# A change to a kernel

A Trainium2 kernel in raw Bass. Each change is traced through the code before it is run; then its result is given, and at the end why.

## The inputs

From the reference program:

~~~python
D_MODEL = 1024
BATCH = 1
SEQ = 128
DEPTH = 1
DEC_BATCH = 1
DEC_SEQ = 512
PAST_LEN = 128
GRID_W = 64
EPS = 1e-6
POOL_WIDTH = 256
POOL_GROUPS = 4
POOL_WINDOWS = (2, 4, 8, 16)
HYENA_WIDTH = 256
HYENA_BANDS = 16
HYENA_EMB = 1 + 2 * HYENA_BANDS
HYENA_FFN = 64
SCONV_WIDTH = 256
NA_HEADS = 8
NA_HEAD_DIM = 64
NA_WIDTH = NA_HEADS * NA_HEAD_DIM
NA_ROWS = 8
NA_COLS = 16
QBLK_COLS = 16
KBLK_COLS = 32
CTX_QBLK = 128
N_BRANCH = 4
IN_WIDTH = POOL_WIDTH + 3 * HYENA_WIDTH + 3 * SCONV_WIDTH + 3 * NA_WIDTH
MOE_GROUPS = 4
MOE_EXPERTS_PER_GROUP = 8
MOE_TOP_K = 2
MOE_D_FF = 256
kernel_name = 'hybrid_dit_step'
~~~

The reference program's inputs, by name, type and shape:

~~~text
x_prompt: float32 [1, 128, 1024]
x_sample: float32 [1, 512, 1024]
cache_k: float32 [1, 1, 128, 8, 64]
cache_v: float32 [1, 1, 128, 8, 64]
c: float32 [1, 1024]
c_ctx: float32 [1024]
w_ada: float32 [1, 1024, 6144]
b_ada: float32 [1, 6144]
norm_mix: float32 [1, 1024]
w_in: float32 [1, 1024, 3328]
w_gate: float32 [1, 1024, 4096]
b_gate: float32 [1, 4096]
pool_w: float32 [1, 4, 64, 64]
pool_scale: float32 [1, 256]
hyena_conv: float32 [1, 3, 768]
hyena_f1: float32 [1, 33, 64]
hyena_fb1: float32 [1, 64]
hyena_f2: float32 [1, 64, 64]
hyena_fb2: float32 [1, 64]
hyena_f3: float32 [1, 64, 256]
hyena_freq: float32 [1, 64]
hyena_decay: float32 [1, 256]
hyena_bias: float32 [1, 256]
sconv_w: float32 [1, 3, 256]
na_rpb: float32 [1, 8, 15, 31]
w_br_a: float32 [1, 256, 1024]
w_br_b: float32 [1, 256, 1024]
w_br_c: float32 [1, 256, 1024]
w_br_d: float32 [1, 512, 1024]
w_out: float32 [1, 1024, 1024]
norm_ffn: float32 [1, 1024]
w_route_group: float32 [1, 1024, 4]
b_route_group: float32 [1, 4]
w_route_exp: float32 [1, 4, 1024, 8]
b_route_exp: float32 [1, 4, 8]
w_e_gate: float32 [1, 4, 8, 1024, 256]
w_e_up: float32 [1, 4, 8, 1024, 256]
w_e_down: float32 [1, 4, 8, 256, 1024]
norm_final: float32 [1024]
~~~

## The kernel

This version passes the check below. Parts that the changes do not touch are left out, as marked.

~~~python
from contextlib import ExitStack
import numpy as np
import concourse.bass as bass
from concourse import mybir
F32 = mybir.dt.float32
U32 = mybir.dt.uint32
I32 = mybir.dt.int32
ALU = mybir.AluOpType
ACT = mybir.ActivationFunctionType
AX = mybir.AxisListType
P = 128
D = 1024
KD = D // P
TC, TL = 128, 512
T = TC + TL
NT = T // P
# ... lines 17 to 19 left out
EXPERTS = NG * NE
# ... lines 21 to 26 left out
WPAD = LPAD + TL + PAD
NBL, NBC = 3 * TL // 4, 3 * TC // 4
HL = TL // 2
# ... lines 30 to 36 left out
TAB = 640
CHUNK = [[(64, 128, 1), (0, 64, 4)], [(0, 128, 1), (128, 128, 2)], [(0, 128, 2), (128, 128, 3)],
         [(0, 128, 3), (128, 64, 5)]]
CAP = 64
HD2 = D // 2
BLOCKS = -(-T // CAP)
LIST = BLOCKS * CAP
NPAIR = 2 * T
# ... lines 45 to 51 stand in the diff
RANKS = list(range(EARLY))
for _i in range(PAIRED // 2):
    RANKS += [LONE + 2 * _i, LONE + 2 * _i + 1]
    RANKS += [(_double if _double and _n < 2 else _single).pop(0) for _n in range(min(EVERY - 2, len(_double) + len(_single)))]
RANKS += _single
assert sorted(RANKS) == list(range(EXPERTS))
BLOCK = []
for _pos, _rank in enumerate(RANKS):
    if _rank < LONE:
        BLOCK += [((_pos,), b) for b in range(2 if EARLY <= _rank < EARLY + WIDE else 1)]
    elif (_rank - LONE) % 2 == 0:
        BLOCK += [((_pos, _pos + 1), 0)]
# ... lines 64 to 69 stand in the diff
V_CHUNKS = (11, 12)
CHUNK_OF = {at // P + i: c for c, at in enumerate(CHUNKS) if c < 11 for i in range(2)}
SLOT = {t: n % 8 for n, t in enumerate([2, 3, 4, 5, 6, 7, 8, 9, 10, 11, 12, 13, 0, 1])}
BRANCHES = [(0, 0, 2), (2, 2, 2), (1, 1, 2), (3, 3, 4)]
PAIRS = [4, 6, 8, 10, 12, 0, 14, 16, 18, 20]
HALF = T // 2
# ... lines 76 to 79 left out
    at, out = 0, {}
# ... lines 81 to 85 left out
CB = layout([("ident", P), ("ones", P), ("before", P), ("negdist", NT), ("gid", NG),
# ... lines 87 to 91 left out
def constants():
    f = np.float32
    blob = np.zeros((P, CB["_"][1]), f)
    def put(name, v):
        blob[:v.shape[0], CB[name][0]:CB[name][1]] = v
# ... lines 97 to 108 left out
    win = np.array([[2, 8], [4, 16]])[i // 64]
# ... lines 110 to 123 left out
    put("place", np.tile(np.arange(2 * CAP), (P, 1)))
# ... lines 125 to 141 left out
    half = turn[None, :] * (np.arange(HL) + 0.5)[:, None]
# ... lines 143 to 150 left out
    dft = np.concatenate([fl.reshape(2, P, 2 * NBL).transpose(1, 0, 2).reshape(P, -1), fc,
# ... lines 152 to 160 left out
    lists = np.full((EXPERTS, LIST), 2.0 * NPAIR, f)
    def window(block, pieces):
        q = QC * block + i[:, None] % QC
        first = np.clip(q - 8, 0, GRID_W - 16)
# ... lines 165 to 171 stand in the diff
    s += [("ada", 1), ("adaT", 0), ("ada", 2), ("adaT", 1), ("adaT", 2), ("ada", 3), ("adaT", 3)]
    s += [("p", 2), ("f1",), ("p", 3), ("f2",)] + pair(4) + [("f3", 0), ("f3", 1)]
    s += pair(6) + [("nrm",)] + pair(8) + pair(10) + [("uT", 0), ("uT", 1)] + pair(12) + pair(0)
    s += [("v", 0), ("v", 1)] + [("dft", k) for k in range(4)] + [("v", t) for t in range(2, NT)]
# ... lines 176 to 253 left out
RING, HELD = 4, 2
SLOTF = 2048
# ... lines 256 to 273 left out
def build(nc, I, O):
    with ExitStack() as ctx:
        def sb(name, n, parts=P, dt=F32):
            return ctx.enter_context(nc.sbuf_tensor(name, [parts, n], dt))
        def sem(name):
            return ctx.enter_context(nc.semaphore(name))
        cb = sb("constants", CB["_"][1])
# ... lines 281 to 290 left out
        RR = sb("ring_region", (RING + HELD) * SLOTF)
        RY = sb("mixer_region", 6 * T)
        RQ = sb("qkv_region", 12 * T)
        RP = sb("padded_region", 8 * WPAD)
        RD = sb("dft_region", 8 * NBL + 2 * NBC + 6 * TL + 2 * TC)
        RB = sb("bias_region", 1792)
        RH = sb("hyena_region", 8800)
        def c_(name, parts=P):
            return cb[0:parts, CB[name][0]:CB[name][1]]
        def v_(name):
            return colv[:, CV[name][0]:CV[name][1]]
        ident = c_("ident")
        hT = RA[:, :].rearrange("p (k t) -> p k t", k=KD)
        ring = [RR[:, SLOTF * s:SLOTF * (s + 1)] for s in range(RING + HELD)]
# ... lines 305 to 311 left out
        x1 = RQ[:, 4 * T:12 * T].rearrange("p (t d) -> p t d", t=NT)
# ... lines 313 to 348 left out
        hb = 6 * TAB
# ... lines 350 to 365 left out
        pwb = ctx.enter_context(nc.sbuf_tensor("pool_w_blocks", [P, 2, P], F32))
# ... lines 367 to 375 left out
        b0 = 504
        def take(n):
            nonlocal b0
            b0 += n
            return RP[:, b0 - n:b0]
# ... lines 381 to 396 left out
        idx = [RB[:, EXPERTS * b:EXPERTS * (b + 1)] for b in range(2)]
# ... lines 398 to 404 left out
        idx_pair = RB[:, 608:608 + PAIRED // 2]
        perm = RB[0:EXPERTS, 736:768]
# ... lines 407 to 419 left out
        fin_n = RH[:, 2 * D:3 * D]
        mod_latent, mod_more = RH[:, 3 * D:3 * D + HD2], RH[:, 3 * D + HD2:4 * D]
        mod_of = [RH[:, HD2 * i:HD2 * (i + 1)] for i in range(2)]
        signed = take(2 * NT)
# ... lines 424 to 429 stand in the diff
        Tx = [[(held[:, quarter * i:quarter * (i + 1)] if i < 3 else T4s[late]).rearrange("p (k t) -> p k t", k=KD // 2)
               for i in range(4)] for late in range(2)]
        Sx = [[x[:, 512 * i:512 * (i + 1)].rearrange("p (k m) -> p k m", k=KD // 2) for i in range(3)]
              for x in (RQ[:, 2432:2432 + 1536], RP[:, 0:1536])]
        kept = [[x[:, HALF * i:HALF * (i + 1)] for i in range(2)] for x in (RQ[:, 3968:3968 + 640], RP[:, 3840:3840 + 640])]
# ... lines 435 to 468 left out
        pair_ps = [ctx.enter_context(nc.psum_tensor(f"pair{i}", [P, 1024], F32)) for i in range(4)]
        raw_d = nc.dram_tensor("mod_sums", [64, P], F32, kind="Internal").ap()
        rows_d = nc.dram_tensor("mod_rows", [64, P], F32, kind="Internal").ap()
        hid_d = nc.dram_tensor("h2_pairs", [NPAIR, D], F32, kind="Internal").ap()
        out_d = nc.dram_tensor("moe_pairs", [NPAIR, D], F32, kind="Internal").ap()
# ... lines 474 to 487 stand in the diff
            sem(n) for n in ("rows_out", "rows_in", "list_init", "list_out", "places_done", "perm_done"))
        rpb_out, cond_in, ada_summed = sem("rpb_out"), sem("cond_in"), sem("modulation_summed")
        win_in, val_out, val_in = sem("window_in"), sem("values_out"), sem("values_in")
        h2_out = [sem(f"h2_out{i}") for i in range(2)]
# ... lines 492 to 506 stand in the diff
        def computed(eng, step):
# ... lines 508 to 512 left out
        def loaded(eng, name):
            slot, nth, _ = PLACE[name]
            eng.wait_ge(ring_full[slot], 16 * nth)
            return ring[slot]
        class Own:
            def __init__(self, eng, s):
                self.eng, self.s, self.n = eng, s, 0
            def put(self, ins):
                self.n += 1
                ins.then_inc(self.s, 1)
            def wait(self):
                self.eng.wait_ge(self.s, self.n)
            def link(self, ins):
                self.put(ins)
                self.wait()
        wsets = [(RR[:, 8192:12288], RQ[:, 0:D], RQ[:, D:2 * D]),
# ... lines 529 to 540 stand in the diff
        xgT = [RP[:, 1920 + HD2 * i:1920 + HD2 * (i + 1)].rearrange("p (k h b) -> p k h b", k=4, h=2)
               for i in range(2)]
        yg = [RP[:, 3 * D + HD2 * i:3 * D + HD2 * (i + 1)] for i in range(BUFS)]
        w_full = [sem(f"expert_weights{i}") for i in range(SETS)]
        wd_full = [sem(f"expert_second_weights{i}") for i in range(SETS)]
        xg_full = [sem(f"gathered{i}") for i in range(BUFS)]
        y_sent = [sem(f"scattered{i}") for i in range(BUFS)]
        xT_full, xT_free, gu_full, gu_free, dn_full, dn_free, sil_done, ht_full, ht_free, ids_ready = (
# ... lines 549 to 555 stand in the diff
        g_input_sums, g_weight_sums, g_kept, gate_mixed, gate_ready = (
            sem(n) for n in ("gate_input_sums", "gate_weight_sums", "gate_product_kept", "gates_mixed", "gates_ready"))
        flags_counted, further_turned = sem("further_counted"), sem("further_listed")
        FC_PS, FL_PS = pair_ps[2][:, 2 * P:3 * P], pair_ps[2][:, HD2 + 2 * P:HD2 + 3 * P]
# ... lines 560 to 566 stand in the diff
        weights_ready, mod_made, further_weighed = (
            sem(n) for n in ("pair_weights_ready", "row_modulation", "further_weights_ready"))
# ... lines 569 to 574 stand in the diff
            eng.wait_ge(list_ready, 1)
            return eng.value_load(ovi[0:1, 2 * NOV:2 * NOV + 1].bitcast(I32), min_val=0, max_val=NOV)
        @block.sync
        def _(sp):
            w_in, w_gate, w_out, w_ada = I["w_in"][0], I["w_gate"][0], I["w_out"][0], I["w_ada"][0]
            sp.dma_start(cb[:, 0:P], I["blob"][:, 0:P]).then_inc(ident_in, 16)
            sp.dma_start(cb[:, P:], I["blob"][:, P:]).then_inc(blob_in, 16)
            sp.dma_start(xrow[:, 0, :], I["x_prompt"][0]).then_inc(x_in, 16)
            sp.dma_start(xrow[:, 1:NT, :], I["x_sample"][0].rearrange("(t p) d -> p t d", p=P)).then_inc(x_in, 16)
            for name, _ in LOADS:
                at_slot, _, reader = PLACE[name]
# ... lines 586 to 594 left out
                else:
# ... lines 596 to 599 left out
                    else:
                        src, at = w_gate, D * BRANCHES[name[1]][1] + CW_ * name[2]
                    sp.dma_start(slot.rearrange("p (k n) -> p k n", k=KD),
                                 src[:, at:at + CW_].rearrange("(k p) n -> p k n", p=P)
                                 ).then_inc(landed, 16)
# ... lines 605 to 610 stand in the diff
            def load_one(dst, src, e, done):
                sp.dma_start(dst, src[e] if isinstance(e, int) else
                             src[bass.ds(e, 1)].rearrange("a p k n -> (a p) k n")).then_inc(done, 16)
            def load_up(e, s, done):
                load_one(wsets[s][0][:, 0], wg, e, done)
                load_one(wsets[s][0][:, 1], wu, e, done)
            def load_down(e, s, done):
                for f in range(2):
                    src = wd[e][:, f, :] if isinstance(e, int) else wd[bass.ds(e, 1)].rearrange("a p k n -> (a p) k n")[:, f, :]
                    sp.dma_start(wsets[s][2][f], src).then_inc(done, 16)
            def load_expert(e, s):
                load_up(e, s, w_full[s])
                load_down(e, s, wd_full[s])
            def early_expert(pos):
                return sp.value_load(lead_ids[0:1, pos:pos + 1].bitcast(I32), min_val=0, max_val=EXPERTS - 1)
            def expert_at(pos):
                return sp.value_load(expert_ids[0:1, pos:pos + 1].bitcast(I32), min_val=0, max_val=EXPERTS - 1)
            sp.wait_ge(lead_ready, 1)
# ... lines 629 to 642 stand in the diff
                sp.wait_ge(gu_full, END[pos - SETS] + 1)
                load_up(e, pos % SETS, w_full[pos % SETS])
                if pos > SETS:
                    sp.wait_ge(dn_full, END[pos - 1 - SETS] + 1)
                    load_down(before, (pos - 1) % SETS, wd_full[(pos - 1) % SETS])
# ... lines 648 to 653 stand in the diff
                with sp.Fori(0, n) as i:
                    sp.wait_ge(dn_full, NBLK + i)
# ... lines 656 to 666 stand in the diff
                sp.dma_start(dst, x1[:, t, :]).then_inc(y_out, 16)
            sp.wait_ge(y_out, 16 * NT)
            sp.wait_ge(kv_out, 32)
        @block.gpsimd
        def _(pool):
            own = Own(pool, pool_own)
            own.put(pool.memset(vrows[0], 0.0))
            own.put(pool.memset(pwb[:], 0.0))
            pool.wait_ge(pool_own, 2)
            for name, src in (("b_ada", I["b_ada"][0].rearrange("(r c) -> r c", c=P)),
# ... lines 677 to 684 left out
                pool.dma_start(vrows[0][a:b, :], src).then_inc(vecs_in, 16)
            for name in ("fb1", "fb2", "freq"):
                a, b = CV[name]
                pool.dma_start(vrows[0][a:b, 0:64], I["hyena_" + name]).then_inc(vecs_in, 16)
            computed(pool, ("adaT", 1))
            pool.dma_start(zt, I["z"]).then_inc(filt_in, 16)
            pool.dma_start(f1s, I["hyena_f1"][0]).then_inc(filt_in, 16)
            pool.dma_start(f2s, I["hyena_f2"][0]).then_inc(filt_in, 16)
            pool.dma_start(f3s, I["hyena_f3"][0]).then_inc(filt_in, 16)
# ... lines 694 to 700 stand in the diff
            pool.dma_start(list_d.rearrange("(e t) a -> e (t a)", e=EXPERTS), I["lists"]).then_inc(list_init, 16)
            pool.dma_start(weight_d.rearrange("(e t) a -> e (t a)", e=EXPERTS), I["lists"]).then_inc(list_init, 16)
            pool.dma_start(rpb_d, bass.AP(I["rpb"].tensor, RPB_PAD + RPB_C // 2 - 8,
# ... lines 704 to 707 left out
            pool.dma_start(RW[0], I["win"]).then_inc(win_in, 16)
# ... lines 709 to 779 left out
            def router_weights():
# ... lines 781 to 786 left out
                pool.dma_start(rbias[:, NG:36], I["b_route_exp"][0].rearrange("g e -> (g e)").partition_broadcast(P)
                               ).then_inc(route_in, 16)
            for b in range(1, 4):
# ... lines 790 to 792 left out
                for dj in range(KD):
                    drained(pool, ("br", b, dj))
                    pool.tensor_tensor(merged[:, dj, :], merged[:, dj, :], gtmp, ALU.add).then_inc(merged_add, 1)
            for t in range(NT):
                k = 0 if t == 0 else 1
# ... lines 798 to 810 stand in the diff
                pool.indirect_dma_start(xg[b], None, hid_rows, bass.IndirectOffsetOnAxis(ap=idx_ap, axis=0),
                                        bounds_check=2 * NPAIR - 1, oob_is_err=False).then_inc(xg_full[b], 16)
            def scatter(b, idx_ap):
                pool.indirect_dma_start(out_rows, bass.IndirectOffsetOnAxis(ap=idx_ap, axis=0), yg[b], None,
                                        bounds_check=2 * NPAIR - 1, oob_is_err=False).then_inc(y_sent[b], 16)
            def rows_of(n):
                at, b = BLOCK[n]
                if len(at) == 2:
                    j = (at[0] - FIRST) // EVERY
                    return idx_pair.bitcast(U32)[:, j:j + 1]
                return idx[b].bitcast(U32)[:, at[0]:at[0] + 1]
            drained(pool, ("perm",))
            pool.wait_ge(h2_out[0], 32 * 3)
# ... lines 824 to 845 stand in the diff
                for i in range(2 * NT):
                    pool.indirect_dma_start(weight_d, bass.IndirectOffsetOnAxis(ap=slotu[:, i:i + 1].bitcast(U32), axis=0),
                                            signed[:, i:i + 1], None).then_inc(list_out, 16)
                pool.wait_ge(list_out, 64 * NT)
                with pool.Fori(0, n) as i:
# ... lines 851 to 859 left out
                    gather(0, idxo[:, 1:2].bitcast(U32))
                    pool.wait_ge(dn_free, i + (NBLK + 1))
# ... lines 862 to 868 stand in the diff
            act.dma_start(vrows[1][0:8, :], I["c_ctx"].rearrange("(r c) -> r c", c=P)).then_inc(cond_in, 16)
            act.dma_start(vrows[1][8:16, :], I["c"][0].rearrange("(r c) -> r c", c=P)).then_inc(cond_in, 16)
            def squares():
                act.wait_ge(blob_in, 16)
                act.wait_ge(x_in, 32)
# ... lines 874 to 876 left out
                own.wait()
                act.activation(rms, ssq, ACT.Sqrt, bias=c_("eps"), scale=1.0 / D).then_inc(rms_done, 1)
# ... lines 879 to 892 left out
            for st in STEPS:
# ... lines 894 to 916 left out
                elif k in ("f1", "f2"):
                    n = 0 if k == "f1" else 1
# ... lines 919 to 925 stand in the diff
                elif k == "p":
# ... lines 927 to 988 left out
                elif k == "part":
                    _, c, h = st
# ... lines 991 to 1023 left out
                elif k == "ob":
                    t = st[1]
                    act.wait_ge(x1_done, 2 * t + 2)
                    own.link(act.activation(junk[:, HD2:D], x1[:, t, HD2:D], ACT.Square, accum_out=ssq[:, t:t + 1]))
                    act.activation(rms[:, t:t + 1], ssq[:, t:t + 1], ACT.Sqrt, bias=ssq_part[:, t:t + 1], scale=1.0 / D
                                   ).then_inc(ssq2_done, 1)
                elif k in ("ha", "hb"):
                    t, k0 = st[1], 4 * int(k == "hb")
                    computed(act, st)
                    if t >= 2 and k0 == 0:
# ... lines 1034 to 1039 stand in the diff
                    act.activation(r5[4], r5[3], ACT.Exp).then_inc(gexp_out, 1)
            def turned(n, u):
# ... lines 1042 to 1044 left out
                act.activation(xgT[u].rearrange("p k h b -> p (k h b)"), MX[u], ACT.Copy).then_inc(xT_free, 1)
            def silu(n, u):
                act.wait_ge(gu_full, n + 1)
                if not isinstance(n, int) or n >= 2:
                    act.wait_ge(gu_free, n - 1)
# ... lines 1050 to 1066 left out
        def _(dve):
            own = Own(dve, dve_own)
            link, put = own.link, own.put
            ts, tt, stt = dve.tensor_scalar, dve.tensor_tensor, dve.scalar_tensor_tensor
# ... lines 1071 to 1128 left out
            def pool_mixer(j):
# ... lines 1130 to 1134 left out
                half = slice(64, P)
# ... lines 1136 to 1206 left out
            def route(t):
# ... lines 1208 to 1255 left out
            def lists(t):
# ... lines 1257 to 1436 left out
            for st in STEPS:
# ... lines 1438 to 1564 left out
                elif k in ("oa", "ob"):
                    t, h = st[1], int(k == "ob")
                    kind, half = min(t, 1), slice(HD2 * h, HD2 * (h + 1))
# ... lines 1568 to 1646 left out
                    put(ts(idx_pair.bitcast(U32), ps(st)[:, 2 * EXPERTS:2 * EXPERTS + PAIRED // 2], 2.0, c_("half"),
                           ALU.mult, ALU.add))
                    for b in range(2):
                        ins = ts(idx[b].bitcast(U32), ps(st)[:, EXPERTS * b:EXPERTS * (b + 1)], 2.0, c_("half"),
                                 ALU.mult, ALU.add)
# ... lines 1652 to 1681 left out
            dve.wait_ge(h2_done, NT)
            for h in range(2):
                at, half = slice(CAP * h, CAP * (h + 1)), slice(HD2 * h, HD2 * (h + 1))
# ... lines 1685 to 1690 stand in the diff
                link(stt(cnt[0:32, 1:2], FC_PS[0:32, 0:1], -2.0, opening, ALU.add, ALU.add))
# ... lines 1692 to 1713 left out
            def hidden_turned(n, u):
                dve.wait_ge(ht_full, n + 1)
                if not isinstance(n, int) or n >= 2:
                    dve.wait_ge(dn_full, n - 1)
                dve.tensor_copy(hidT[u], MH[u][:, 0:P]).then_inc(ht_free, 1)
            def result(n, b, u, sent, col):
                stt(mod_of[u], mod_more, wprompt[:, col:col + 1], mod_latent, ALU.mult, ALU.add).then_inc(mod_made, 1)
                dve.wait_ge(mod_made, n + 1)
                dve.wait_ge(dn_full, n + 1)
                if not isinstance(sent, int) or sent:
                    dve.wait_ge(y_sent[b], sent)
                stt(yg[b], MD[u], wsize[:, col:col + 1], mod_of[u], ALU.mult, ALU.mult).then_inc(dn_free, 1)
            def result_of(n):
# ... lines 1727 to 1732 stand in the diff
                    spread_weights()
# ... lines 1734 to 1740 left out
                elif n == LATE - 2:
# ... lines 1742 to 1747 stand in the diff
                with dve.Fori(0, n) as i:
                    dve.wait_ge(ov_idx_in, i * 64 + 64)
                    ts(idxo[:, 1:2].bitcast(U32), idxo[:, 0:1], 2.0, c_("half_"), ALU.mult, ALU.add
                       ).then_inc(ov_idx_ready, 1)
                    hidden(i + NBLK, 0)
                    hidden_turned(i + NBLK, 0)
                    stt(wsize[:, ROWCOLS:ROWCOLS + 1], wfurther, -1.0, wfurther, ALU.mult, ALU.max).then_inc(further_weighed, 1)
# ... lines 1755 to 1768 stand in the diff
                    link(dve.reciprocal(rstd[:, t:t + 1], rms[:, t:t + 1]))
                    stt(x1[:, t, :], x1[:, t, :], rstd[:, t:t + 1], fin_n, ALU.mult, ALU.mult).then_inc(fin_done, 1)
        @block.tensor
        def _(pe):
# ... lines 1773 to 1799 left out
            def project(t, first, last):
                w = loaded(pe, ("win", CHUNK_OF[t])).rearrange("p (k n) -> p k n", k=KD)
                at = P * t - CHUNKS[CHUNK_OF[t]]
                for kt in range(first, last):
                    if t == 2:
# ... lines 1805 to 1810 stand in the diff
                    if kt % 2 == 0:
                        w = loaded(pe, ("wout", kt // 2)).rearrange("p (k n) -> p k n", k=2)
                    if t == 0 and half == 0:
# ... lines 1814 to 1819 stand in the diff
                a, j = HD * (h % 2), h // 2
# ... lines 1821 to 1835 left out
            for n, st in enumerate(STEPS):
# ... lines 1837 to 1842 stand in the diff
                    ins = turn(p_[:, 0:16], vrows[1][0:16, :], 16)
                elif k == "vec":
                    pe.wait_ge(blob_in, 16)
                    pe.wait_ge(vecs_in, 16 * 11)
# ... lines 1847 to 1853 stand in the diff
                    ins = wide(p_, f2s, sn[:, 2, :], True, True, 64)
                elif k == "f3":
                    pe.wait_ge(sin_out, 2)
# ... lines 1857 to 1921 left out
                elif k == "idft":
# ... lines 1923 to 1927 left out
                    for i in range(6):
                        at = 512 * (i // 3)
                        ins = mm(p_[:, at:at + NR], ysp[:, i, P * c:P * (c + 1)], IL[:, i, 0:NR],
# ... lines 1931 to 1937 stand in the diff
                    for h, name in enumerate(loads_of(st)):
# ... lines 1939 to 1946 left out
                elif k == "ckT":
                    pe.wait_ge(cache_in, 32)
# ... lines 1949 to 2035 left out
                elif k in ("oa", "ob"):
                    t, half = st[1], int(k == "ob")
                    ins = out_half(t, half, BEGUN if t and not half else 0, KD)
                elif k in ("ha", "hb"):
                    t, half = st[1], int(k == "hb")
# ... lines 2041 to 2096 left out
                elif k == "perm":
                    drained(pe, ("blocks",))
                    ins = into_order(p_)
# ... lines 2100 to 2105 stand in the diff
                mm(FC_PS[0:1, 8:9], cnt[0:32, 0:1], c_("ones")[0:32, 0:1], start=True, stop=True).then_inc(flags_counted, 1)
# ... lines 2107 to 2171 left out
            def up_of(n):
                at = BLOCK[n][0]
                if len(at) == 1:
                    pos = at[0]
# ... lines 2176 to 2180 left out
            def down_of(n):
                at = BLOCK[n][0]
                if len(at) == 1:
                    pos = at[0]
# ... lines 2185 to 2215 left out
            with pe.If(n > 0):
                with pe.Fori(0, n) as i:
                    turn_x(i + NBLK, 0, 0, i * 16 + 16 * (USES[0] + 1), i + NBLK)
# ... lines 2219 to 2224 stand in the diff
        "hyena_freq", "hyena_decay", "hyena_bias", "sconv_w", "w_br_a", "w_br_b", "w_br_c", "w_br_d", "w_out",
        "norm_ffn", "w_route_group", "b_route_group", "w_route_exp", "b_route_exp", "w_e_gate", "w_e_up", "w_e_down",
        "norm_final"]
# ... lines 2228 to 2246 left out
~~~

## The check

Each version is built for the chip and then run in the instruction-level simulator with its race detector on. The run must end, and the outputs must be finite and agree with the reference within bounds. A version can fail by a data race, a semaphore race, a deadlock, NaN or inf, wrong values, a read of memory that it has not written, or a refusal by the build. The simulator fills memory that was never written with NaN and refuses most reads of bytes that still belong to an earlier tile.

## Change 1, to the kernel above

~~~diff
--- before.py
+++ after.py
@@ -45,7 +45,7 @@
 NOV = 20
 EARLY, WIDE, PAIRED = 4, 6, 12
 LONE = EXPERTS - PAIRED
-EARLY_FROM = 12
+EARLY_FROM = 15
 HALFCAP = CAP // 2
 FIRST, EVERY = EARLY, 5
 _double, _single = list(range(EARLY, EARLY + WIDE)), list(range(EARLY + WIDE, LONE))
@@ -64,6 +64,7 @@
 NBLK = len(BLOCK)
 END = {pos: n for n, (at, b) in enumerate(BLOCK) for pos in at}
 LATE = 4
+KEPT = 2
 W0 = 384
 CW_ = 256
 CHUNKS = [256, 512, 768, 1024, 1280, 1536, 0, 1792, 2048, 2304, 2560, 2816, 3072]
@@ -165,7 +166,7 @@
         k = np.concatenate([np.tile(at + np.arange(n), GR) for at, n in pieces])[None, :]
         return np.where((k >= first) & (k < first + 16), 0.0, NEG)
     win = np.concatenate([window(1, PIECES[1:3]), window(0, PIECES[0:2]), window(3, PIECES[3:5])], 1).astype(f)
-    return {"blob": blob, "dft": dft, "z": z, "lists": lists, "win": win}
+    return {"blob": blob, "dft": dft, "z": z, "lists": lists, "win": win, "zero": np.zeros((1, D), f)}
 HALVES = {n: (4 + i // 2, i % 2) for i, n in enumerate([0, 1, 2, 3, 4, 5, 6, 7, 8, 10, 12, 14, 16, 18, 21, 22])}
 def make_steps():
     s = [("cond",), ("vec",), ("ada", 0)] + [("xT", t) for t in range(NT)]
@@ -424,6 +425,10 @@
         ROWCOLS = 2 * EXPERTS + PAIRED // 2
         wsize, wprompt = take(ROWCOLS + 1), take(ROWCOLS + 1)
         wfurther = take(1)
+        tok, tok_second, tok_in = take(KEPT), take(KEPT), take(KEPT * NT).rearrange("p (t i) -> p t i", i=KEPT)
+        assert b0 <= 1920
+        hot = [[RQ[:, 2048 + P * t:2048 + P * (t + 1)] for t in range(4)] + [RP[:, 8 * T:8 * T + P]],
+               [RH[:, 8192 + P * t:8192 + P * (t + 1)] for t in range(4)] + [RB[:, 128:256]]]
         held = RR[:, RING * SLOTF:(RING + HELD) * SLOTF]
         quarter = KD // 2 * HALF
         T4s = [RQ[:, 1152:1152 + quarter], RP[:, 2560:2560 + quarter]]
@@ -474,14 +479,15 @@
         rpb_d = nc.dram_tensor("rpb_by_column", [HEADS * RPB_R, QC, 2 * QC], F32, kind="Internal").ap()
         val_d = nc.dram_tensor("latent_values", [TL, HEADS * HD], F32, kind="Internal").ap()
         weight_d = nc.dram_tensor("slot_weights", [EXPERTS * LIST, 1], F32, kind="Internal").ap()
+        x1_d = nc.dram_tensor("mixed_rows", [T, D], F32, kind="Internal").ap()
         list_d = nc.dram_tensor("slot_lists", [EXPERTS * LIST, 1], F32, kind="Internal").ap()
         psum_full = [sem(f"psum_full{i}") for i in range(4)]
         psum_free = [sem(f"psum_free{i}") for i in range(4)]
         ring_full = [sem(f"ring_full{i}") for i in range(RING + HELD)]
-        blob_in, vecs_in, x_in, filt_in, dft_in, cache_in, bias01_in, pw_in, route_in, nfin_in = (
-            sem(n) for n in ("blob_in", "vecs_in", "x_in", "filt_in", "dft_in", "cache_in", "bias01_in",
-                             "pw_in", "route_in", "nfin_in"))
-        shift_ready, shift_done = sem("router_shift_products"), sem("router_shift_done")
+        blob_in, vecs_in, x_in, filt_in, dft_in, cache_in, bias01_in, route_in, nfin_in = (
+            sem(n) for n in ("blob_in", "vecs_in", "x_in", "filter_and_pool_weights_in", "dft_in", "cache_in", "bias01_in",
+                             "route_in", "nfin_in"))
+        shift_ready = sem("router_shift_products")
         raw_out = [sem(f"mod_sums_out{h}") for h in range(2)]
         raw_in, brows_in, rows_made = sem("mod_sums_in"), sem("row_biases_in"), sem("mod_rows_made")
         rows_out, rows_in, list_init, list_out, places_done, perm_done = (
@@ -492,15 +498,15 @@
         bias_in = [sem(f"bias_in{i}") for i in range(2)]
         x_again, kv_out, y_out = sem("x_again"), sem("kv_out"), sem("y_out")
         dve_own, act_own, pool_own = sem("dve_own"), sem("act_own"), sem("pool_own")
-        (vec_done, scT_done, ssq_done, rms_done, xn_done, mod1_done, modulated, ident_in, rows_cleared, sin_in, sin_out, env_done, filt_done,
+        (rms_done, xn_done, mod1_done, modulated, ident_in, rows_cleared, sin_in, sin_out, env_done, filt_done,
          abs_done, conv_done, u_done, hs_done, ysp_done, ya_pooled, yb_done, yc_done, padded_read, bias_ready01,
-         bias_ready, exp_in, exp_out, merged_add, orow_done, mod_done, x1_done, ssq2_done, rms2_done,
+         bias_ready, exp_in, exp_out, merged_add, orow_done, x1_done, ssq2_done,
          h2a_done, h2_done, gexp_in, gexp_out, mask_done, slots_done, flags_done, sel_done, list_ready) = (
-            sem(n) for n in ("vec_done", "scT_done", "ssq_done", "rms_done", "xn_done", "mod1_done", "modulated", "ident_in", "rows_cleared", "sin_in",
+            sem(n) for n in ("rms_done", "xn_done", "mod1_done", "modulated", "ident_in", "rows_cleared", "sin_in",
                              "sin_out", "env_done", "filt_done", "abs_done", "conv_done", "u_done", "hs_done",
                              "ysp_done", "ya_pooled", "yb_done", "yc_done", "padded_read", "bias_ready01",
-                             "bias_ready", "exp_in", "exp_out", "merged_add", "orow_done", "mod_done",
-                             "x1_done", "ssq2_done", "rms2_done", "h2a_done", "h2_done", "gexp_in", "gexp_out",
+                             "bias_ready", "exp_in", "exp_out", "merged_add", "orow_done",
+                             "x1_done", "ssq2_done", "h2a_done", "h2_done", "gexp_in", "gexp_out",
                              "mask_done", "slots_done", "flags_done", "sel_done", "list_ready"))
         def ps(step):
             return pair_ps[AT[step] % 4]
@@ -529,12 +535,14 @@
                  (RA[:, 0:4096], RA[:, 4096:5120], RD[:, 5120:6144]),
                  (RR[:, 0:4096], RR[:, 4096:5120], RR[:, 5120:6144]),
                  (RD[:, 0:4096], RR[:, 6144:7168], RR[:, 7168:8192]),
-                 (RH[:, 4096:8192], RD[:, 4096:5120], RY[:, 2816:3840])]
+                 (RQ[:, 4 * T:4 * T + 4096], RQ[:, 4 * T + 4096:12 * T], RD[:, 4096:5120]),
+                 (RH[:, 4096:8192], RH[:, 1024:2048], RY[:, 2816:3840])]
         wsets = [(ab.rearrange("p (g h x) -> p g h x", g=2, h=2),
                   ab.rearrange("p (g k f) -> p k g f", g=2, k=KD), c) for ab, *c in wsets]
         SETS = len(wsets)
         BUFS = 4
         USES = [len(range(u, NBLK, BUFS)) for u in range(BUFS)]
+        SENT = [len(range(u, NBLK - KEPT, BUFS)) for u in range(BUFS)]
         xg = [RY[:, HD2 * i:HD2 * (i + 1)] for i in range(BUFS)]
         sil, hid, hidT = ([RY[:, 2 * D + P * (2 * n + i):2 * D + P * (2 * n + i + 1)] for i in range(2)]
                           for n in range(3))
@@ -549,7 +557,7 @@
             sem(n) for n in ("moe_x_turned", "moe_x_drained", "moe_up_full", "moe_up_free", "moe_down_full",
                              "moe_down_free", "moe_silu_done", "moe_hidden_turned", "moe_hidden_drained",
                              "expert_ids_ready"))
-        scatters_done, pool_steps = sem("scatters_done"), sem("pool_steps")
+        scatters_done = sem("scatters_done")
         input_sums, weight_sums, product_kept = (
             sem(n) for n in ("input_sums", "weight_sums", "product_kept"))
         x_rest = sem("x_again_latent")
@@ -560,7 +568,10 @@
         ov_idx_in, ov_idx_ready = sem("further_idx_in"), sem("further_idx_ready")
         ov_w = sem("further_weights")
         MX, MG, MH, MD = ([pair_ps[n][:, HD2 * i:HD2 * (i + 1)] for i in range(2)] for n in range(4))
-        fin_d = [RR[:, 2 * D * i:2 * D * (i + 1)].rearrange("p (s d) -> p s d", s=2) for i in range(NT)]
+        fin_d = [x.rearrange("p (s d) -> p s d", s=2) for x in
+                 [RR[:, 2 * D * i:2 * D * (i + 1)] for i in range(4)] + [RD[:, 0:2 * D]]]
+        pairs_cleared = sem("pair_rows_cleared")
+        tail_full, hot_ready = sem("tail_sums_full"), sem("one_hots_ready")
         fin_in = [sem(f"pair_rows_in{t}") for t in range(NT)]
         fin_sum, fin_sq, fin_rms, fin_done = (sem(f"final_{n}") for n in ("sum", "x2", "rms", "done"))
         folded_u = sem("hyena_input_folded")
@@ -569,6 +580,8 @@
         weights_listed, weights_spread, weights_ordered = (
             sem(n) for n in ("pair_weights_listed", "pair_weights_spread", "pair_weights_in_order"))
         WL_PS, WP_PS = pair_ps[3][0:EXPERTS, 512:512 + 2 * CAP], pair_ps[3][:, 768:896]
+        wout_read = sem("output_weights_read")
+        x1_out, gates_kept = sem("mixed_rows_out"), sem("gate_rows_kept")
         lead_chosen, lead_ready = sem("early_experts_chosen"), sem("early_expert_ids_ready")
         block = ctx.enter_context(nc.Block())
         def n_further(eng):
@@ -605,6 +618,8 @@
             computed(sp, ("gq", GPAIRS[-1]))
             sp.dma_start(x1[:, 0, :], I["x_prompt"][0]).then_inc(x_again, 16)
             sp.dma_start(x1[:, 1:NT, :], I["x_sample"][0].rearrange("(t p) d -> p t d", p=P)).then_inc(x_rest, 16)
+            sp.dma_start(out_d,
+                         bass.AP(I["zero"].tensor, 0, [[0, NPAIR], [1, D]])).then_inc(pairs_cleared, 16)
             wg = I["w_e_gate"].rearrange("l g e (h p k) f -> (l g e) p h (k f)", h=2, p=P)
             wu = I["w_e_up"].rearrange("l g e (h p k) f -> (l g e) p h (k f)", h=2, p=P)
             wd = I["w_e_down"].rearrange("l g e (k p) n -> (l g e) p k n", p=P)
@@ -629,14 +644,23 @@
             computed(sp, ("br", 3, KD - 1))
             for pos in range(2):
                 load_expert(early_expert(pos), pos)
+            third, fourth = early_expert(2), early_expert(3)
+            sp.wait_ge(wout_read, 1)
+            load_down(fourth, 3, wd_full[3])
+            sp.wait_ge(wout_read, 2)
+            load_up(third, 2, w_full[2])
             computed(sp, ("ob", NT - 1))
-            for pos in range(2, EARLY):
-                load_expert(early_expert(pos), pos)
+            load_down(third, 2, wd_full[2])
+            load_up(fourth, 3, w_full[3])
             computed(sp, ("route", NT - 1))
             sp.wait_ge(h2_done, NT)
             sp.wait_ge(ids_ready, 1)
-            for pos in range(EARLY, SETS):
-                load_expert(expert_at(pos), pos)
+            sp.wait_ge(x1_out, 16 * NT)
+            load_expert(expert_at(EARLY), EARLY)
+            e = expert_at(EARLY + 1)
+            load_up(e, EARLY + 1, w_full[EARLY + 1])
+            sp.wait_ge(gates_kept, 1)
+            load_down(e, EARLY + 1, wd_full[EARLY + 1])
             before = None
             for pos in range(SETS, EXPERTS):
                 e = expert_at(pos)
@@ -648,6 +672,15 @@
                 before = e
             sp.wait_ge(dn_full, END[EXPERTS - 1 - SETS] + 1)
             load_down(before, (EXPERTS - 1) % SETS, wd_full[(EXPERTS - 1) % SETS])
+            def load_pairs(t):
+                for i in range(2):
+                    sp.dma_start(fin_d[t][:, i, :], out_d[i * T + t * P:i * T + (t + 1) * P, :]).then_inc(fin_in[t], 16)
+            sp.wait_ge(w_full[(EXPERTS - 1) % SETS], 32 * ((EXPERTS - 1) // SETS + 1))
+            sp.wait_ge(dn_full, NBLK - KEPT)
+            sp.wait_ge(scatters_done, 1)
+            for t in range(NT):
+                load_pairs(t)
+                sp.dma_start(x1[:, t, :], x1_d[P * t:P * (t + 1), :]).then_inc(fin_in[t], 16)
             n = n_further(sp)
             sp.wait_ge(dn_full, NBLK)
             with sp.If(n > 0):
@@ -656,11 +689,10 @@
                     e = sp.value_load(ovi[0:1, bass.ds(i, 1)].bitcast(I32), min_val=0, max_val=EXPERTS - 1)
                     load_up(e, 0, ov_w)
                     load_down(e, 0, ov_w)
-            sp.wait_ge(scatters_done, 1)
-            for t in range(NT):
-                for s in range(2):
-                    sp.dma_start(fin_d[t][:, s, :], out_d[s * T + t * P:s * T + (t + 1) * P, :]
-                                 ).then_inc(fin_in[t], 16)
+                sp.wait_ge(scatters_done, 2)
+                for t in range(NT):
+                    sp.wait_ge(fin_in[t], 48)
+                    load_pairs(t)
             for t in range(NT):
                 sp.wait_ge(fin_done, t + 1)
                 dst = O[0][0] if t == 0 else O[1][0][(t - 1) * P:t * P, :]
@@ -694,7 +726,7 @@
             pool.dma_start(decay, I["hyena_decay"][0].partition_broadcast(P)).then_inc(filt_in, 16)
             for g in range(4):
                 a = 64 * (g % 2)
-                pool.dma_start(pwb[a:a + 64, g // 2, a:a + 64], I["pool_w"][0, g]).then_inc(pw_in, 16)
+                pool.dma_start(pwb[a:a + 64, g // 2, a:a + 64], I["pool_w"][0, g]).then_inc(filt_in, 16)
             for c in range(4):
                 computed(pool, ("adaT", c))
             pool.dma_start(RD[:, 0:dft_n], I["dft"]).then_inc(dft_in, 16)
@@ -798,13 +830,13 @@
                 pool.wait_ge(h2a_done, t + 1)
                 if t == 0:
                     pool.wait_ge(rows_in, 128)
+                    pool.dma_start(fin_n, I["norm_final"].partition_broadcast(P)).then_inc(nfin_in, 16)
                 pool.tensor_tensor(h2row[:, t % 2, :], h2row[:, t % 2, :], rowb[:, 6 + k, :], ALU.add
                                    ).then_inc(h2_done, 1)
                 pool.wait_ge(h2_done, t + 1)
                 for s in range(2):
                     pool.dma_start(hid_d[s * T + t * P:s * T + (t + 1) * P, :], h2row[:, t % 2, :]
                                    ).then_inc(h2_out[t % 2], 16)
-            pool.dma_start(fin_n, I["norm_final"].partition_broadcast(P)).then_inc(nfin_in, 16)
             hid_rows = hid_d.rearrange("n (h d) -> (n h) d", h=2)
             out_rows = out_d.rearrange("n (h d) -> (n h) d", h=2)
             def gather(b, idx_ap):
@@ -824,22 +856,27 @@
             pool.wait_ge(h2_out[1], 32 * 2)
             for n in range(BUFS):
                 gather(n, rows_of(n))
-            for n in range(NBLK):
+            pool.wait_ge(pairs_cleared, 16)
+            for n in range(NBLK - KEPT):
                 if n + BUFS < NBLK:
                     pool.wait_ge(xT_full, n + 1)
                     gather(n % BUFS, rows_of(n + BUFS))
                 pool.wait_ge(dn_free, n + 1)
                 scatter(n % BUFS, rows_of(n))
+            for u in range(BUFS):
+                pool.wait_ge(y_sent[u], 16 * SENT[u])
+            pool.sem_inc(scatters_done, 1)
             def step_over():
-                pool.sem_inc(pool_steps, 1)
+                pool.sem_inc(pool_own, 1)
             pool.wait_ge(slots_done, 1)
             pool.wait_ge(list_init, 32)
             pool.wait_ge(weights_ready, 1)
             n = n_further(pool)
-            for u in range(BUFS):
-                pool.wait_ge(y_sent[u], 16 * USES[u])
+            pool.wait_ge(dn_free, NBLK)
             pool.wait_ge(xg_full[0], 16 * USES[0])
             with pool.If(n > 0):
+                for kept in range(NBLK - KEPT, NBLK):
+                    scatter(kept % BUFS, rows_of(kept))
                 for i in range(2 * NT):
                     pool.indirect_dma_start(list_d, bass.IndirectOffsetOnAxis(ap=slotu[:, i:i + 1].bitcast(U32), axis=0),
                                             c_("pair")[:, i:i + 1], None).then_inc(list_out, 16)
@@ -862,7 +899,9 @@
                     step_over()
                     scatter(0, idxo[:, 1:2].bitcast(U32))
                     pool.wait_ge(y_sent[0], i * 16 + 16 * (USES[0] + 1))
-            pool.sem_inc(scatters_done, 1)
+                for u in range(1, BUFS):
+                    pool.wait_ge(y_sent[u], 16 * USES[u])
+                pool.sem_inc(scatters_done, 1)
         @block.scalar
         def _(act):
             own = Own(act, act_own)
@@ -919,7 +958,7 @@
                     act.wait_ge(sin_in, n + 1)
                     act.activation(sn[:, 2 + n, :], sn[:, 0, :], ACT.Sin).then_inc(sin_out, 1)
                 elif k == "f3" and st[1] == 0:
-                    act.wait_ge(filt_in, 80)
+                    act.wait_ge(filt_in, 144)
                     for t in range(NT):
                         act.activation(env[:, t, :], decay, ACT.Exp, scale=c_("negdist")[:, t:t + 1]
                                        ).then_inc(env_done, 1)
@@ -1034,6 +1073,8 @@
                         computed(act, ("route", t - 2))
                     frees(act.activation(hturned[t % 2][:, k0:k0 + 4, :],
                                          ps(st)[:, 0:HD2].rearrange("p (k t) -> p k t", k=4), ACT.Copy), st)
+                    if k0:
+                        act.dma_start(x1_d[P * t:P * (t + 1), :], x1[:, t, :]).then_inc(x1_out, 16)
                 elif k == "perm":
                     act.wait_ge(gexp_in, 1)
                     act.activation(gx[1], gx[0], ACT.Exp)
@@ -1685,6 +1726,7 @@
                 put(dve.tensor_copy(mod_latent[at], rowb[at, 1, half]))
                 put(tt(mod_more[at], rowb[at, 0, half], rowb[at, 1, half], ALU.subtract))
             own.wait()
+            dve.sem_inc(gates_kept, 1)
             def count_further():
                 dve.wait_ge(flags_counted, 1)
                 nb = BLOCKS
@@ -1727,6 +1769,27 @@
                 at, b = BLOCK[n]
                 col = 2 * EXPERTS + (at[0] - FIRST) // EVERY if len(at) == 2 else EXPERTS * b + at[0]
                 result(n, n % BUFS, n % 2, 16 * (n // BUFS), col)
+            def kept_tokens():
+                for i, rows in enumerate((rows_of_kept(n) for n in range(NBLK - KEPT, NBLK))):
+                    put(dve.tensor_copy(tok[:, i:i + 1], rows))
+                own.wait()
+                link(ts(tok, tok, c_("half_"), None, ALU.subtract))
+                link(ts(tok_second, tok, 2.0 * T, -2.0 * T, ALU.is_ge, ALU.mult))
+                link(tt(tok, tok, tok_second, ALU.add))
+                for t in range(NT):
+                    put(ts(tok_in[:, t, :], tok, 0.5, -1.0 * P * t, ALU.mult, ALU.add))
+                own.wait()
+            def rows_of_kept(n):
+                at, b = BLOCK[n]
+                if len(at) == 2:
+                    j = (at[0] - FIRST) // EVERY
+                    return idx_pair.bitcast(U32)[:, j:j + 1]
+                return idx[b].bitcast(U32)[:, at[0]:at[0] + 1]
+            def one_hots(i):
+                for t in range(NT):
+                    put(ts(hot[i][t], c_("place"), tok_in[:, t, i:i + 1], None, ALU.is_equal))
+                own.wait()
+                dve.sem_inc(hot_ready, 1)
             for n in range(NBLK):
                 hidden(n, n % 2)
                 if n == 0:
@@ -1742,6 +1805,10 @@
                     list_further()
                 elif n == LATE - 1:
                     pair_slots()
+                elif n == NBLK - 9:
+                    kept_tokens()
+                elif n in (NBLK - 8, NBLK - 7):
+                    one_hots(n - NBLK + 8)
             result_of(NBLK - 1)
             n = n_further(dve)
             with dve.If(n > 0):
@@ -1755,14 +1822,19 @@
                     ts(wprompt[:, ROWCOLS:ROWCOLS + 1], wfurther, 0.0, None, ALU.is_lt).then_inc(further_weighed, 1)
                     dve.wait_ge(further_weighed, i * 2 + 2)
                     result(i + NBLK, 0, 0, i * 16 + 16 * USES[0], ROWCOLS)
+                for i in range(KEPT):
+                    for t in range(NT):
+                        dve.memset(hot[i][t], 0.0).then_inc(hot_ready, 1)
+                for t in range(NT):
+                    dve.wait_ge(fin_in[t], 48 + 32)
             dve.wait_ge(nfin_in, 16)
             for n in range(NT + 1):
                 if n < NT:
-                    a, b = fin_d[n][:, 0, :], fin_d[n][:, 1, :]
-                    dve.wait_ge(fin_in[n], 32)
-                    tt(a, a, b, ALU.add).then_inc(fin_sum, 1)
+                    dve.wait_ge(fin_in[n], 48)
+                    tt(x1[:, n, :], x1[:, n, :], fin_d[n][:, 1, :], ALU.add).then_inc(fin_sum, 1)
                     dve.wait_ge(fin_sum, n + 1)
-                    tt(x1[:, n, :], x1[:, n, :], a, ALU.add).then_inc(fin_sq, 1)
+                    dve.wait_ge(tail_full, n + 1)
+                    tt(x1[:, n, :], pair_ps[n % 2][:, :], x1[:, n, :], ALU.add).then_inc(fin_sq, 1)
                 if n:
                     t = n - 1
                     dve.wait_ge(fin_rms, t + 1)
@@ -1805,6 +1877,10 @@
                         pe.wait_ge(modulated, 2 * kt + 2)
                     ins = wide(ps(("p", t)), w[:, kt, at:at + P], hT[:, kt, :], kt == 0, kt == KD - 1)
                 return ins
+            IDLE = {("hb", NT - 1): 1, ("route", NT - 1): 1, ("count",): 5, ("blocks",): 1, ("perm",): 1}
+            def keep_busy(out, times):
+                for _ in range(times):
+                    mm(out, ident, cb[:, 0:384], start=True, stop=True)
             BEGUN = 4
             def out_half(t, half, first, last):
                 for kt in range(first, last):
@@ -1814,6 +1890,8 @@
                         pe.wait_ge(merged_add, 2 * KD + kt + 1)
                     ins = mm(ps(("ob" if half else "oa", t))[:, 0:HD2], merged[:, kt, P * t:P * (t + 1)],
                              w[:, kt % 2, HD2 * half:HD2 * (half + 1)], start=(kt == 0), stop=(kt == KD - 1))
+                    if t == NT - 1 and half and kt in (1, 5):
+                        ins.then_inc(wout_read, 1)
                 return ins
             def attention_s(m):
                 h, t = job(m)
@@ -1837,6 +1915,8 @@
                 k, p_ = st[0], ps(st)
                 if n >= 4:
                     drained(pe, STEPS[n - 4])
+                if st in IDLE:
+                    keep_busy(p_[:, 512:896], IDLE[st])
                 if k == "cond":
                     pe.wait_ge(ident_in, 16)
                     pe.wait_ge(cond_in, 16 * 2)
@@ -1847,7 +1927,7 @@
                     nr = CV["_"][1]
                     ins = turn(p_[:, 0:nr], vrows[0][0:nr, :], nr)
                 elif k == "f1":
-                    pe.wait_ge(filt_in, 80)
+                    pe.wait_ge(filt_in, 144)
                     ins = wide(p_, f1s, zt, True, True, 64)
                 elif k == "f2":
                     pe.wait_ge(sin_out, 1)
@@ -1931,7 +2011,7 @@
                                  start=(i % 3 == 0), stop=(i % 3 == 2))
                 elif k == "pw":
                     pe.wait_ge(ya_pooled, 4)
-                    pe.wait_ge(pw_in, 64)
+                    pe.wait_ge(filt_in, 144)
                     ins = wide(p_, pwb[:, st[1], :], pooled[:, st[1], :], True, True)
                 elif k == "v":
                     t = st[1]
@@ -2100,6 +2180,7 @@
                 ins.then_inc(psum_full[n % 4], 1)
             for st in STEPS[-4:]:
                 drained(pe, st)
+            keep_busy(MD[0][:, 0:384], 9)
             def count_further():
                 pe.wait_ge(flags_done, 1)
                 mm(FC_PS[0:32, 0:1], c_("before")[0:32, 0:32], cnt[0:32, 0:1], start=True, stop=True)
@@ -2219,6 +2300,27 @@
                     up(i + NBLK, 0, 0, ov_w, i * 64 + 64, i + NBLK)
                     turn_hidden(i + NBLK, 0, i + NBLK)
                     down(i + NBLK, 0, 0, ov_w, i * 64 + 64, i + NBLK)
+                pe.wait_ge(hot_ready, KEPT + KEPT * NT)
+                for t in range(NT):
+                    pe.wait_ge(fin_in[t], 48 + 32)
+            pe.wait_ge(xT_free, NBLK)
+            pe.wait_ge(gu_free, NBLK)
+            pe.wait_ge(hot_ready, KEPT)
+            for t in range(NT):
+                pe.wait_ge(fin_in[t], 48)
+                if t >= 2:
+                    pe.wait_ge(fin_sq, t - 1)
+                halves = [pair_ps[t % 2][:, HD2 * h:HD2 * (h + 1)] for h in range(2)]
+                for h in range(2):
+                    mm(halves[h], ident, fin_d[t][:, 0, HD2 * h:HD2 * (h + 1)], start=True, stop=False)
+                if t == 0:
+                    pe.wait_ge(dn_free, NBLK)
+                for i in range(KEPT):
+                    for h in range(2):
+                        rows = slice(CAP * h, CAP * (h + 1))
+                        ins = mm(halves[h], hot[i][t][rows], yg[(NBLK - KEPT + i) % BUFS][rows, :], start=False,
+                                 stop=(i == KEPT - 1))
+                ins.then_inc(tail_full, 1)
     return nc
 _INS = ["x_prompt", "x_sample", "cache_k", "cache_v", "c", "c_ctx", "w_ada", "b_ada", "norm_mix", "w_in", "w_gate",
         "b_gate", "pool_w", "pool_scale", "hyena_conv", "hyena_f1", "hyena_fb1", "hyena_f2", "hyena_fb2", "hyena_f3",
~~~

### Trace

1. Hunks in order.
- `EARLY_FROM` 12 to 15; `KEPT = 2`; new input `zero`.
- New `tok`, `tok_second`, `tok_in` from RP, and `hot` in RQ, RP, RH, RB.
- DRAM `x1_d`. Semaphores: `pw_in` folded into `filt_in`, several dropped, six named ones added.
- `wsets` gains a sixth set over the x1 region; the RH set gets a new first down half.
- `fin_d` moves its last tile to RD.
- sp: zeroing of `out_d`, early loads split by `wout_read`, waits on `x1_out` and `gates_kept`, earlier pair loads and x1 reload.
- pool: `fin_n` load moved to t=0, scatters stop at `NBLK - KEPT`.
- act: x1 stored in `hb`.
- dve: tokens, one-hots, new final sum. pe: `keep_busy`, tail matmuls.

2. Block numbers. EXPERTS is 32 and LONE is 20. NBLK = 4 + 12 + 10 + 6 = 32. BUFS is 4, USES is 8 each, SENT is 8, 8, 7, 7. Kept blocks 30 and 31 sit in `yg[2]` and `yg[3]`. RANKS after the first four take five per round for five rounds, so round six starts at position 29. Block 30 is therefore the pair (29, 30) and block 31 is position 31.

3. Does merging `pw_in` leave a short count? zt, f1s, f2s, f3s and decay give 80, four pool weights give 64, total 144. Every printed wait asks for 144, the full total, so no subset can satisfy it. The pool queue has no wait between decay and the pool weights, so `f1` cannot stall on itself.

4. Semaphore budget. Removed: pw_in, shift_done, vec_done, scT_done, ssq_done, mod_done, rms2_done, pool_steps, eight. Added: pairs_cleared, tail_full, hot_ready, wout_read, x1_out, gates_kept, and two more for SETS = 6, eight. The total is unchanged. Users of the removed names in hidden lines cannot be seen.

5. Early weights against `w_out`. `wout_read` rises after kt=1 and kt=5 of the last `ob`; by the Trainium skill's TensorE page, matmuls complete in program order, so 1 means `("wout", 0)` is read and 2 means the first three are. `load_down(fourth, 3)` writes RR[6144:8192], slot 3; `load_up(third, 2)` writes slots 0 and 1; slot 2 and RD wait for `ob`. This is right if wout 0..3 lie in slots 3, 0, 1, 2 or 3, 1, 0, 2. PLACE is left out; the split matches exactly one such rotation.

6. Set 4 over x1, RQ[2560:7680]. Before `load_expert(expert_at(EARLY), EARLY)`, sp waits `h2_done` NT, the last route, and `x1_out` 80, which is five stores of 16. ACT issues each store in `hb`; it waited `x1_done` 2t+2 in `ob`. All old readers are finished and the copy has landed. Reload from `x1_d` is on sp after that wait.

7. Set 5's first down half, RH[1024:2048]. Are gate rows still needed there? `load_down(e, EARLY + 1...)` waits `gates_kept`, raised by DVE after `own.wait()` over the copies from rowb 0 and 1. The up half RH[4096:8192] waits `h2_done` NT. `fin_n`, RH[2048:3072], is now written after `h2a_done` 1. With mod_latent at RH[3072:], this layout suggests row 2 belongs to kind 0, used only by t=0; the rowb definition is left out.

8. Final loads. sp waits `w_full[1]` at 32*6 = 192 (positions 1, 7, 13, 19, 25, 31), `dn_full` 30, `scatters_done` 1. Sets still live are 29%6=5, 30%6=0, 31%6=1: RH, RY, RR[8192:12288], RQ[0:2048], RA, RD[5120:6144]. Loads touch RR[0:8192], RD[0:2048], RQ[2560:7680]. Nothing overlaps, and position 28 (set 4) is block 29, inside `dn_full` 30.

9. Scatter accounting. Gathers reach n+4 = 31 at n = 27, before the loop ends at 29. Pool waits `pairs_cleared` 16 before the first scatter, so zeros cannot land late. Waits of 128, 128, 112, 112 on `y_sent` match SENT. Block 31 waits 16*7 = 112 on `y_sent[3]`, reached at block 27. No cycle: block 30 and 31 results need no further scatter.

10. Tokens. idx is 2*pair + half, less `half_` gives 2*pair; values from 1280 up lose 1280; half of it minus 128t is the column. An empty slot, 5120 if the listed default applies, ends at 1920 - 128t, at least 1408, and matches nothing. Each dependent DVE step has `link` or `own.wait()`, as the skill demands for same-engine reads.

11. Could an empty slot carry NaN into 0 times NaN? Its xg row is skipped by the bounds check and keeps older data: what RY held before or an earlier gather, finite where written. `yg` is written over all 128 rows by the stt. RY is 6*T wide and xg uses the first 2048 columns.

12. Where do the one-hots live? RQ[2048:2560] lies between set 0 and x1; RP[5120:5248] starts exactly after yg ends at 5120; RH[8192:8704] is beyond set 5 and below 8800. RB[128:256] lies past idx (0:64) and below `idx_pair` at 608; other RB names are left out. `assert b0 <= 1920` guards the tokens against xgT.

13. Tail PSUM. PE uses pairs 0 and 1 after `xT_free` 32 and `gu_free` 32, so MX and MG are drained. Each half is one 512-column bank, opened by the ident matmul with start=True. Half 0 then uses rows 0:64 and half 1 rows 64:128, so the two row tiles go to different banks. t=2 waits `fin_sq` 1, raised by DVE's read of pair 0. DVE's add has one PSUM input.

14. `keep_busy` writes columns 512:896, bank 1 of the step's pair, after `drained(pe, STEPS[n - 4])`; the later one uses MD[0] after the last four drains, ahead of block 0 on the same engine. 128x384 in fp32 fits a bank. `cb` is loaded long before.

15. The n > 0 branch: pool scatters kept blocks into `out_d` while sp's first `load_pairs` may be reading it, with no printed order between them. That is a race only if some expert overflows. Counts there otherwise agree: 80 on `fin_in`, 12 on `hot_ready`, 2 on `scatters_done`. Whether this input takes the branch depends on hidden routing; the block plan gives six experts 128 places and treats overflow as a fallback.

16. Weighing: the main path closes everywhere the lines are printed. The conditional race of step 15 ranks first among risks, then RB[128:256] and the ring rotation. The riskiest new access, set 4 over x1, is closed by `sp.wait_ge(x1_out, 16 * NT)`. The forecast is a pass.

Verdict before the run: it passes the check (chance of passing: 76 in 100).

### Result

The version failed with a data race.

~~~text
RaceCondition: Single-core race (core 0)
WRITE(moe_pairs) without proper synchronization with prior op READ(moe_pairs) that updates pair_rows_in0 to 16, but this WRITE only waited on pair_rows_in0 >= 0. Both are SDMA packets (numbered per (queue, engine) ring, over the whole run, in the order their producers registered them): prior is packets on HWDGE queue of SP (qSPDynamicHW) engines 0,1,2,3,4,5,6,7,8,9,10,11,12,13,14,15 (#197 on engine 0); current is packet #200 on SWDGE queue 0 (qPoolDynamic) engine 0: different DMA queues, and nothing but a waited semaphore orders packets across queues. Remedy: wait the earlier DMA's semaphore b [cut]
Prior Instruction I-915 :  SP DMACopy wait:S[scatters_done]>=1 out=[dt.float32@ring_region_set:[[12288, 128], [1, 1024]]] in=[dt.float32@moe_pairs_set:[[1024, 128], [1, 1024]]] queue=qSPDynamicHW mode=Copy oob_is_err=True cce_op=AluOpType.bypass single_packet=False ant_dge_precooked=True  update:S[pair_rows_in0]+=16
Current Instruction I-1568 :  PL DMACopy out=[dt.float32@moe_pairs_set:[[512, 2560], [1, 512]]] in=[dt.float32@padded_region_set+4096:[[5312, 128], [1, 512]], dt.uint32@bias_region_set+613:[[1792, 128], [1, 1]], R[Pool_val_2559_1566]] queue=qPoolDynamic mode=Copy oob_is_err=False cce_op=AluOpType.bypass single_packet=False ant_dge_precooked=False  update:S[scattered2]+=16
~~~

## Trying a fix

Step 15. Its branch was taken: I-1568 is the scatter of block 30 (`padded_region` +4096 is `yg[2]`, `bias_region` +613 the column for j=5), and I-915 is the tile 0, i=0 read by `load_pairs`. The branch must wait for 48, all three DMAs, on every `fin_in`. The message's remedy is cut.

~~~diff
--- before.py
+++ after.py
@@ -876,4 +876,6 @@
             pool.wait_ge(xg_full[0], 16 * USES[0])
             with pool.If(n > 0):
+                for t in range(NT):
+                    pool.wait_ge(fin_in[t], 48)
                 for kept in range(NBLK - KEPT, NBLK):
                     scatter(kept % BUFS, rows_of(kept))
~~~

The five waits put every scatter of the branch, those of the further blocks included, after both first reads of each tile. They close no cycle: sp issues these loads after `dn_full` 30 and `scatters_done` 1, before anything in its own branch. The second reads raise `fin_in` only after `scatters_done` 2, so after these waits. What remains is a fault further on in the taken branch or in the tail, where `RB[128:256]` rests on left-out names. Chance of passing: 83 in 100.

The patched version passed the check.

The run confirms that the five waits on `fin_in` order the branch's scatters and that no other fault appears in this run; it was not run on a chip. The patch cures the fault for the check. It gives up, only where n > 0, the overlap of SP's first loads with the scatters of blocks 30 and 31 and with the list and weight scatters, which touch other tensors. The early loads stay.

## Why change 1 failed

The deciding rule is on the Trainium skill's DMA page: being issued earlier does not order one DMA before another of a different queue, and the page has the issuing engine wait for the first one's full completion count before it issues the dependent one. Before the change, the one `scatters_done` increment stood after Pool's whole branch, so every scatter had landed before SP's first pair read.

By the code a chip's result would survive (not run): in this branch SP reloads both halves, and PE and DVE wait for 80 before using them.

On a chip. Only the checker objects to this; by the code and the pages no harm to the result on a chip follows (not run).

The trace in hindsight. Step 15 found the right lines and saw no order between them. It then set the race aside as hanging on hidden routing, and step 16 forecast a pass. That this input would not take the overflow branch was the unchecked assumption; the run took it.

Before the run, the printed code could not give n, but it showed an unordered pair on a path that the change had plainly built and counted for: 80 on `fin_in`, 2 on `scatters_done`, one-hots cleared. A reachable race found in the text should have outweighed hope about the input.

Step 15 also did not follow the reload to see that the first read is thrown away. The patched version's pass bears out the place of the race.

To carry over. When a change starts a DRAM read early on one queue and a conditional branch on another queue writes the same tensor, check that the branch's writes are ordered after that read: by a wait for the read's full semaphore count, made by the issuing engine or by one that it waits on in turn. A later reload protects the values but does not order the accesses.
